# A change to a kernel

A Trainium2 kernel in raw Bass for eight cores. Each change is traced through the code before it is run; then its result is given, and at the end why.

## The inputs

From the reference program:

~~~python
D_MODEL = 2048
BATCH = 1
SEQ = 512
DEPTH = 1
GRID_W = 64
CTX_LEN = 256
EPS = 1e-6
NEG_INF = -1e30
NA_HEADS = 16
NA_HEAD_DIM = 64
NA_WIDTH = NA_HEADS * NA_HEAD_DIM
NA_WIN_H = 8
NA_WIN_W = 16
NA_QBLOCK_W = 16
NA_BAND_W = NA_QBLOCK_W + NA_WIN_W
NA_SCALE = NA_HEAD_DIM ** -0.5
MLA_HEADS = 8
MLA_NOPE_DIM = 128
MLA_ROPE_DIM = 64
MLA_V_DIM = 128
MLA_WIDTH = MLA_HEADS * MLA_V_DIM
MLA_Q_RANK = 768
MLA_KV_RANK = 512
MLA_Q_BLOCK = 128
MLA_SCALE = (MLA_NOPE_DIM + MLA_ROPE_DIM) ** -0.5
ROPE_THETA = 10000.0
PEER_HEADS = 8
PEER_N_KEYS = 128
PEER_N_EXPERTS = PEER_N_KEYS * PEER_N_KEYS
PEER_KEY_DIM = 256
PEER_TOPK = 16
PEER_TOKEN_BLOCK = 128
IN_SPLITS = (NA_WIDTH, NA_WIDTH, NA_WIDTH, MLA_Q_RANK, MLA_KV_RANK, MLA_ROPE_DIM, D_MODEL, D_MODEL)
IN_COLS = sum(IN_SPLITS)
kernel_name = 'hybrid_natten_mla_peer_dit_block'
_drawn_inputs = setup_inputs
def setup_inputs(seed: int = 0) -> dict:
    key = jax.random.key(seed)
    ks = jax.random.split(key, 24)
    f32 = jnp.float32
    L = DEPTH
    def nrm(k, shape, scale):
        return jax.random.normal(k, shape, f32) * scale
    def gain(k, shape):
        return 1.0 + 0.1 * jax.random.normal(k, shape, f32)
    return {
        'x': nrm(ks[0], (BATCH, SEQ, D_MODEL), 1.0),
        'c': nrm(ks[1], (BATCH, D_MODEL), 1.0),
        'ctx': nrm(ks[2], (BATCH, CTX_LEN, D_MODEL), 1.0),
        'c_ctx': nrm(ks[3], (D_MODEL,), 1.0),
        'w_ada': nrm(ks[4], (L, D_MODEL, 6 * D_MODEL), 0.5 * D_MODEL ** -0.5),
        'b_ada': nrm(ks[5], (L, 6 * D_MODEL), 0.01),
        'g_pre_mix': gain(ks[6], (L, D_MODEL)),
        'g_post_mix': gain(ks[7], (L, D_MODEL)),
        'g_pre_ffn': gain(ks[8], (L, D_MODEL)),
        'g_post_ffn': gain(ks[9], (L, D_MODEL)),
        'w_in': nrm(ks[10], (L, D_MODEL, IN_COLS), D_MODEL ** -0.5),
        'na_rpb': nrm(ks[11], (L, NA_HEADS, 2 * NA_WIN_H - 1, 2 * NA_WIN_W - 1), 0.1),
        'mla_g_q': gain(ks[12], (L, MLA_Q_RANK)),
        'mla_w_q_b': nrm(ks[13], (L, MLA_Q_RANK, MLA_HEADS * (MLA_NOPE_DIM + MLA_ROPE_DIM)), MLA_Q_RANK ** -0.5),
        'mla_g_kv': gain(ks[14], (L, MLA_KV_RANK)),
        'mla_w_kv_b': nrm(ks[15], (L, MLA_KV_RANK, MLA_HEADS * (MLA_NOPE_DIM + MLA_V_DIM)), MLA_KV_RANK ** -0.5),
        'w_branch_a': nrm(ks[16], (L, NA_WIDTH, D_MODEL), NA_WIDTH ** -0.5),
        'w_branch_b': nrm(ks[17], (L, MLA_WIDTH, D_MODEL), MLA_WIDTH ** -0.5),
        'w_out': nrm(ks[18], (L, D_MODEL, D_MODEL), D_MODEL ** -0.5),
        'peer_w_query': nrm(ks[19], (L, D_MODEL, PEER_HEADS * PEER_KEY_DIM), D_MODEL ** -0.5),
        'peer_subkeys': nrm(ks[20], (L, PEER_HEADS, 2, PEER_N_KEYS, PEER_KEY_DIM // 2), (PEER_KEY_DIM // 2) ** -0.5),
        'peer_u': nrm(ks[21], (L, PEER_N_EXPERTS, D_MODEL), D_MODEL ** -0.5),
        'peer_v': nrm(ks[22], (L, PEER_N_EXPERTS, D_MODEL), (PEER_HEADS * PEER_TOPK) ** -0.5),
    }
def setup_inputs(seed=0):
    import zlib
    import numpy as np
    out = dict(_drawn_inputs(seed))
    spreads = {}
    factors = {}
    for name, (base, spread) in spreads.items():
        noise = np.random.default_rng([zlib.crc32(name.encode()), seed]).standard_normal(out[name].shape)
        drawn = base * np.exp(spread * noise) if base else spread * noise
        out[name] = jnp.asarray(drawn.astype(out[name].dtype))
    for name, factor in factors.items():
        out[name] = (out[name] * factor).astype(out[name].dtype)
    return out
~~~

## The kernel

This version passes the check below. Parts that the changes do not touch are left out, as marked.

~~~python
import numpy as np
import concourse.bass as bass
from concourse import mybir
F32 = mybir.dt.float32
F32R = mybir.dt.float32r
U32 = mybir.dt.uint32
ALU = mybir.AluOpType
ACT = mybir.ActivationFunctionType
AX = mybir.AxisListType
NCORES = 8
P = 128
D = 2048
KD = D // P
OWN = 64
ROWS, GRID_W = 8, 64
COLS = GRID_W // NCORES
BAND = 24 * ROWS
CTX = 256
NKV = BAND + CTX
# ... lines 20 to 25 left out
RANK = 512
NRC = RANK // P
QRANK = 768
PAIRS = 8
# ... lines 30 to 40 stand in the diff
MOD_UNITS = tuple(KD // r for r in MOD_ROWS)
FILL = [("ada2", u) for u in range(ADA2)] + [("gt2_dve", u) for u in range(GT2_DVE)]
SIZE = {"mod0": 2048, "mod1": 2048, "mod2": 2048, "mod3": 1536, "ckv": 1024, "kpe": 1024, "ka": 2048, "va": 2048, "qa": 2048, "cq": 1536, "gate": 2048,
        "qb": 1536, "wkn": 2048, "wv": 1024, "wa": 2048, "wb": 2048, "wo": 2048, "wq": 2048, "gt2": 2048,
        "ada2": 2048, "gt2_dve": 2048}
def unit_order():
    units, fill = [], iter(FILL)
    def take(name, *ids):
        units.extend((name, i) for i in ids)
    def filler(n):
        units.extend(next(fill) for _ in range(n))
# ... lines 52 to 70 left out
    for i in range(3):
        take("qa", 2 * i, 2 * i + 1)
        take("ka", 5 + i)
        filler(2)
    take("qa", 6, 7)
    for i in range(4):
        take("va", i)
# ... lines 78 to 101 stand in the diff
    take("wa", *range(4, 8))
    take("wb", *range(4, 8))
    take("wo", *range(16))
    take("wq", *range(16))
    take("gt2", *range(GT2_UNITS))
    return units
NA_GATES = dict(zip((0, 2, 3, 4, 5, 6, 7, 8), range(8, 24, 2)))
ML_UNITS = [("gate", 24), ("gate", 26), ("gate", 28), ("gate", 30), ("wa", 0), ("wa", 2)]
UNITS = unit_order()
AT = {u: n for n, u in enumerate(UNITS)}
PE_UNITS = [u for u in UNITS if u not in FILL]
# ... lines 113 to 121 stand in the diff
        pe_free.append(max([PE_AT[u] + 1 for u in under if u in PE_AT], default=0))
        fill_free.append(max([FILL.index(u) + 1 for u in under if u not in PE_AT], default=0))
        places.append(at)
# ... lines 125 to 130 stand in the diff
FILL_CQ = 20
N_VEC = 58
VEC_B, VEC_PRE, VEC_GQ, VEC_GKV = 0, 32, 48, 54
U_SLOTS = V_SLOTS = 7
# ... lines 135 to 141 left out
def build(nc, a):
    m = {}
    def region(at, *spec):
        for name, shape, dt in spec:
            n = (4 * int(np.prod(shape[1:])) + 31) // 32 * 32
            m[name] = nc.alloc_sbuf_tensor_at(name, shape, dt, offset=at)
            at += n
        assert at <= nc.sbuf_usable_end, (spec[0][0], at, nc.sbuf_usable_end)
        return at
    fixed = region(16512,
                   ("ident", [P, P], F32), ("ones", [P, P], F32), ("halves", [P, P], F32),
                   ("iota", [P, 16], F32), ("vecs", [P, N_VEC], F32), ("cvec", [P, 2 * KD], F32), ("csig", [P, 2 * KD], F32),
                   ("csilu", [P, 2 * KD + 32], F32), ("c1", [P, KD], F32), ("mod1", [P, 32, 2], F32), ("scale1", [P, KD, 2], F32),
                   ("eps", [P, 1], F32), ("ckv_ss", [P, 8], F32), ("ckv_root", [P, 8], F32), ("ckv_rs", [P, 8], F32),
                   ("ss", [P, 8], F32), ("root", [P, 8], F32), ("rs", [P, 8], F32),
                   ("nmax", [P, 16], F32), ("nraw", [P, 4], F32), ("rsum", [P, 16], F32), ("rinv", [P, 16], F32),
# ... lines 158 to 165 stand in the diff
    region(rest_at, ("x_rest", [P, KD, TC - NKV], F32))
    assert kv_at + 16896 >= region(kv_at, ("sq", [P, 2, TC], F32), ("xsum", [P, TC], F32), ("xroot", [P, TC], F32), ("xrs", [P, TC], F32),
           ("mrow", [P, 384], F32))
    assert kv_at + 4 * PAIRS * NKV + 14336 >= region(
        kv_at + 16896, ("kpe", [P, NKV], F32), ("kpe_s", [P, NKV], F32), ("key_cos", [P, NKV], F32), ("key_sin", [P, NKV], F32))
    region(rest_at + 4096, ("qn", [P, 512], F32))
    region(rest_at, ("qz", [P, PAIRS, 2, OWN], F32), ("qa_sb", [P, 512], F32), ("cqn", [P, 384], F32), ("cqT", [P, 6, OWN], F32),
           ("qnT", [P, MPAIRS, P], F32), ("qpe", [P, MPAIRS, 64], F32),
# ... lines 174 to 185 stand in the diff
    pq_at = kv_at + 6 * 4096
    region(ckv_at, ("subk", [P, 16, P], F32), ("q_sb", [P, 2, 512], F32), ("qT", [P, 8, P], F32), ("sc", [P, 8, P], F32),
           ("cand", [P, 2, 256], F32), ("cand2", [P, 4, P], F32))
    region(x_at,
# ... lines 190 to 207 left out
    M = type("M", (), m)
    ps = nc.alloc_psum_tensor("ps", [P, 8, 512], F32)
    psf = ps[:, :, :].rearrange("p b n -> p (b n)")
    sem = nc.alloc_semaphore
    w_ld = [sem(f"w_loaded{i}") for i in range(W_SEMS)]
    unit_done = sem("unit_done")
# ... lines 214 to 221 stand in the diff
         "eps_ready", "c_sigmoid_ready", "c_silu_ready", "x_squares", "x_squares_added", "x_square_sums", "x_root_ready",
         "x_rs_ready", "x_normed", "mod_rows_ready", "mod_columns", "mod1_ready", "scale1_ready", "h_even_ready",
         "h_odd_ready", "h_own_ready"))
# ... lines 225 to 233 stand in the diff
     ml_rinv, ml_p, ml_t, ml_pT, ml_pv, ml_olat, ob_ok) = (sem(n) for n in (
         "na_bias_masked", "na_scores", "na_biased", "na_max_ready", "na_exp_ready", "na_rinv_ready", "na_probs",
# ... lines 236 to 249 stand in the diff
    half = lambda h: slice(OWN * h, OWN * h + OWN)
    def parts(k):
        return (M.x_kv[:, k, 0:BAND], 0), (M.x_kv[:, k, BAND:NKV], 1), (M.x_rest[:, k, :], 0)
    with nc.Block() as block:
        @block.sync
        def _(sp):
            sp.dma_start(M.cvec[:, :], a["cvec"]).then_inc(c_ld, 16)
            for g in range(MOD_GROUPS):
                ks = slice(4 * g, 4 * g + 4)
# ... lines 259 to 275 stand in the diff
            sp.dma_start(a["out"], M.out[:, :, :]).then_inc(out_st, 16)
            sp.wait_ge(out_st, 16)
        @block.gpsimd
        def _(pool):
            pool.memset(M.acc[:, :, :], 0.0).then_inc(acc_zero, 1)
            pool.wait_ge(acc_zero, 1)
            pool.memset(M.kpe[:, :], 0.0).then_inc(kpe_zero, 1)
            pool.dma_start(M.acc[0:1, 0:3, :].rearrange("p s n -> p (s n)"), a["b_ada2"]).then_inc(acc_ld, 16)
# ... lines 284 to 288 left out
            for t in range(OWN + 2):
                if t == N_EARLY:
                    pool.wait_ge(unit_done, done("gt2", GT2_UNITS - 1))
# ... lines 292 to 295 left out
                if t >= 2:
                    if t - 2 >= V_SLOTS:
                        pool.wait_ge(pv_ok, t - 2 - V_SLOTS + 1)
                    gather(t - 2, v_slot, v_ld, "peer_v")
        @block.scalar
        def _(act):
            for name in ("ones", "ident", "vecs", "halves", "iota", "own_rope", "swap"):
                act.dma_start(m[name][:], a[name]).then_inc(const_ld, 16)
            for name in ("key_cos", "key_sin"):
                act.dma_start(m[name][:, :], a[name]).then_inc(kt_ld, 16)
            act.wait_ge(c_ld, 16)
            act.activation(M.csig[:, :], M.cvec[:, :], ACT.Sigmoid).then_inc(csig_ok, 1)
            for k in range(KD):
# ... lines 309 to 313 left out
                act.activation(M.sq[:, k % 2, NKV:TC], M.x_rest[:, k, :], ACT.Square).then_inc(sq_ok, 1)
            act.wait_ge(ss_ok, 1)
            act.wait_ge(eps_ok, 1)
            act.activation(M.xroot[:, :], psf[:, 1024:1024 + TC], ACT.Sqrt, bias=M.eps[:, 0:1], scale=1.0 / D).then_inc(xroot_ok, 1)
            for g in range(MOD_GROUPS):
                k0, k1 = MOD_CHUNKS[g]
                act.wait_ge(unit_done, done(f"mod{g}", MOD_UNITS[g] - 1))
                if g:
                    act.wait_ge(cols_ok, g)
                act.activation(M.mrow[:, 0:64 * (k1 - k0)], ps[:, 7, 0:64 * (k1 - k0)], ACT.Copy).then_inc(rows_ok, 1)
# ... lines 324 to 330 left out
            act.wait_ge(unit_done, done("ckv", 7))
            for c in range(NCH):
                act.activation(M.ckv_tok[:, c, :], ps[:, c, :], ACT.Square, accum_out=M.ckv_ss[:, c:c + 1]).then_inc(ckv_sq, 1)
# ... lines 334 to 337 left out
            for c in range(NCH):
                act.activation(M.ckv_tok[:, c, :], ps[:, c, :], ACT.Copy, scale=M.ckv_rs[:, c:c + 1]).then_inc(ckv_ok, 1)
            def k_copy(b):
                act.wait_ge(unit_done, done("ka", b))
                act.activation(M.kT[:, b, :], ps[:, K_BANKS[b % 2], 0:NKV], ACT.Copy).then_inc(k_ok, 1)
# ... lines 343 to 347 left out
            act.wait_ge(unit_done, done("kpe", 0))
            act.dma_start(M.bias[:, :, :], a["bias"]).then_inc(na_ld, 16)
            act.dma_start(M.mask[:, :], a["mask"]).then_inc(na_ld, 16)
# ... lines 351 to 359 left out
            def v_copy(g):
                act.wait_ge(unit_done, done("va", 4 * g + 3))
                act.activation(M.val[:, :, 512 * g:512 * g + 512], ps[:, 1:4, :], ACT.Copy)
                act.activation(M.val_end[:, g, :], ps[:, 4, 0:256], ACT.Copy).then_inc(v_ok, 1)
            act.wait_ge(unit_done, done("qa", 7))
            act.activation(M.qa_sb[:, :], ps[:, 5, :], ACT.Copy).then_inc(qa_ok, 1)
            act.wait_ge(qa_t, 1)
            act.wait_ge(qz_zero, 1)
            for p in range(2):
                z = half(p)
                last = act.activation(M.qz[z, :, p, :].rearrange("p (h c) t -> p h c t", h=2),
                                      ps[z, 0, :].rearrange("p (c h t) -> p h c t", h=2, t=OWN), ACT.Copy, scale=NA_SCALE)
# ... lines 372 to 378 stand in the diff
            act.activation(M.cqn[:, :], ps[:, 6, 0:384], ACT.Copy, scale=M.rs[:, 0:1]).then_inc(cqn_ok, 1)
            act.wait_ge(cq_t, 1)
            for c in range(6):
                last = act.activation(M.cqT[:, c, :], ps[:, 0, P * (c % 3) + OWN * (c // 3):P * (c % 3) + OWN * (c // 3) + OWN], ACT.Copy,
                                      scale=M.vecs[:, VEC_GQ + c:VEC_GQ + c + 1])
            last.then_inc(cqT_ok, 1)
            act.wait_ge(unit_done, done("qb", 5))
            act.activation(M.qn[:, :], ps[:, 5, :], ACT.Copy).then_inc(qb_ok, 1)
            v_copy(1)
            def gate_copy(b):
                act.wait_ge(unit_done, done("gate", 8 * b + 7))
                act.activation(M.sg[:, b // 2, b % 2, :], ps[:, GATE_BANKS[b], :], ACT.Copy).then_inc(gate_ok, 1)
            act.wait_ge(q_t, 1)
# ... lines 392 to 397 stand in the diff
                act.activation(M.na_p[:, s % 2, :], ps[:, 6 * (s % 2), 0:NKV], ACT.Exp, bias=M.nmax[:, s:s + 1],
                               accum_out=M.rsum[:, s:s + 1]).then_inc(na_exp, 1)
            def na_pT_(s):
                act.wait_ge(na_t, s + 1)
                b = 3 + 2 * (s % 2)
                act.activation(M.na_pT[:, s % 2, 0:3, :], ps[:, b, 0:384].rearrange("p (c n) -> p c n", n=P), ACT.Copy)
                act.activation(M.na_pT[half(s % 4 // 2), s % 2, 3, :], ps[half(s % 4 // 2), b, 384:512], ACT.Copy).then_inc(na_pT, 1)
# ... lines 405 to 415 left out
            for c in range(MPAIRS):
                if c % 2:
                    act.wait_ge(unit_done, done("wkn", c // 2))
# ... lines 419 to 422 left out
            for s in range(MPAIRS + 3):
                if s == 4:
                    gate_copy(3)
                if s < MPAIRS:
# ... lines 427 to 429 left out
                    act.activation(M.ml_p[:, s % 2, :], psf[:, 1024 * (s % 2) + 64:1024 * (s % 2) + 64 + TC], ACT.Exp,
                                   bias=M.nmax[:, 8 + s:9 + s], scale=MLA_SCALE, accum_out=M.rsum[:, 8 + s:9 + s]).then_inc(ml_exp, 1)
# ... lines 432 to 437 left out
            for j in range(2):
                act.wait_ge(y_t, j + 1)
                for h in range(2):
                    last = act.activation(M.yT[:, 8 * j + 4 * h:8 * j + 4 * h + 4, :],
# ... lines 442 to 452 stand in the diff
                act.wait_ge(h2_t, j + 1)
                for h in range(2):
                    last = act.activation(M.h2T[:, 8 * j + 4 * h:8 * j + 4 * h + 4, :],
                                          ps[:, 4 + j, :].rearrange("p (c h t) -> p h c t", h=2, t=OWN)[:, h], ACT.Copy)
                last.then_inc(h2T_ok, 1)
            act.activation(M.h2_hi[:, :, :], M.h2[:, :, :], ACT.Copy).then_inc(h2_hi_ok, 1)
            act.activation(M.ident_r[:, :], M.ident[:, :], ACT.Copy).then_inc(ident_r_ok, 1)
            for j in range(2):
                act.wait_ge(unit_done, done("wq", 8 * j + 7))
                act.activation(M.q_sb[:, j, :], ps[:, 6 + j, :], ACT.Copy).then_inc(q_ok, 1)
# ... lines 463 to 466 left out
                act.activation(M.sc[:, 4 * j:4 * j + 4, :], ps[:, j, :].rearrange("p (c n) -> p c n", n=P), ACT.Copy
                               ).then_inc(sc_ok, 1)
            act.wait_ge(te_ok, 2)
            act.activation(M.tex[:, :, :], M.te[:, :, :], ACT.Exp).then_inc(tex_ok, 1)
            for b in range(OWN // BATCH):
                act.wait_ge(dsum_ok, b + 1)
# ... lines 473 to 479 stand in the diff
        def _(dve):
            dve.memset(M.eps[:, :], EPS).then_inc(eps_ok, 1)
            dve.memset(M.csilu[:, 2 * KD:], 0.0).then_inc(csilu_ok, 1)
# ... lines 483 to 487 left out
            for k in range(KD):
                dve.wait_ge(sq_ok, k + 1)
                dve.wait_ge(sq_sum, k + 1)
                dve.tensor_tensor(M.xsum[:, :], M.xsum[:, :], M.sq[:, k % 2, :], ALU.add).then_inc(sq_sum, 1)
# ... lines 492 to 495 left out
            def fill(n):
                for u in range(taken[0], taken[0] + n):
                    at, (k, section) = AT[FILL[u]], (u % KD, u // KD)
                    dve.wait_ge(w_ld[at % W_SEMS], 16 * (at // W_SEMS + 1))
                    if u:
                        dve.wait_ge(fill_used, u)
                    dve.scalar_tensor_tensor(M.acc[:, section, :], M.w[:, PLACE[at]:PLACE[at] + D], M.c1[:, k:k + 1],
                                             M.acc[:, section, :], ALU.mult, ALU.add).then_inc(fill_used, 1)
                taken[0] += n
            def x_normed(k0, k1):
                for k in range(k0, k1):
                    dve.tensor_tensor(M.x_kv[:, k, :], M.x_kv[:, k, :], M.xrs[:, 0:NKV], ALU.mult)
                    dve.tensor_tensor(M.x_rest[:, k, :], M.x_rest[:, k, :], M.xrs[:, NKV:TC], ALU.mult).then_inc(xn_ok, 1)
            dve.wait_ge(const_ld, 16 * 7)
            dve.wait_ge(csilu_ok, 3)
            dve.wait_ge(acc_ld, 16)
            x_normed(0, 2)
            for g in range(MOD_GROUPS):
# ... lines 514 to 518 left out
                for t in range(2):
                    dve.tensor_tensor(M.mod1[:, KD * t + k0:KD * t + k1, :].rearrange("p (j n) c -> p j n c", j=2),
                                      ps[:, 6, 0:64 * (k1 - k0)].rearrange("p (n t j r) -> p t j n r", t=2, j=2, r=32)[:, t, :, :, 0:2],
                                      M.vecs[:, VEC_B + KD * t + k0:VEC_B + KD * t + k1].rearrange("p (j n) -> p j n", j=2)
                                      .unsqueeze(3).to_broadcast([P, 2, (k1 - k0) // 2, 2]), ALU.add).then_inc(mod1_ok, 1)
                dve.wait_ge(mod1_ok, 2 * g + 2)
                dve.scalar_tensor_tensor(M.scale1[:, k0:k1, :], M.mod1[:, KD + k0:KD + k1, :], 1.0,
                                         M.vecs[:, VEC_PRE + k0:VEC_PRE + k1].unsqueeze(2).to_broadcast([P, k1 - k0, 2]),
                                         ALU.add, ALU.mult).then_inc(scale1_ok, 1)
# ... lines 528 to 535 left out
            dve.tensor_copy(M.h_own[:, :, :], M.x_kv[:, :, 0:OWN]).then_inc(h_own_ok, 1)
# ... lines 537 to 540 left out
            def rope(out, src, tmp, cos, sin, mul, mul_n, ok):
                x1, x2 = src[:, :, 0:32], src[:, :, 32:64]
# ... lines 543 to 548 left out
                dve.tensor_tensor(out[:, :, 32:64], out[:, :, 32:64], tmp[1], ALU.add).then_inc(ok, 1)
            dve.wait_ge(unit_done, done("kpe", 0))
            dve.wait_ge(kpe_zero, 1)
            dve.tensor_copy(M.kpe[half(0), :], ps[half(0), 6, 0:NKV])
            dve.tensor_copy(M.kpe[half(1), 0:TC - NKV], ps[half(1), 6, 0:TC - NKV]).then_inc(kpe_ok, 1)
            dve.memset(M.qz[:, :, :, :], 0.0).then_inc(qz_zero, 1)
            fill(FILL_KPT)
            dve.wait_ge(kpe_ok, 1)
            dve.wait_ge(kt_ld, 32)
            dve.tensor_tensor(M.kpT[:, :], M.kpe[:, :], M.key_cos[:, :], ALU.mult)
            dve.wait_ge(kp_t, 1)
            dve.tensor_tensor(M.kpe_s[:, :], ps[:, 6, 0:NKV], M.key_sin[:, :], ALU.mult).then_inc(kp_mul, 1)
            dve.wait_ge(kp_mul, 1)
            dve.tensor_tensor(M.kpT[:, :], M.kpT[:, :], M.kpe_s[:, :], ALU.add).then_inc(kpT_ok, 1)
            dve.wait_ge(na_ld, 32)
            dve.tensor_tensor(M.bias[:, :, :], M.bias[:, :, :], M.mask[:, :].unsqueeze(1).to_broadcast([P, PAIRS, BAND]),
                              ALU.add).then_inc(bm_ok, 1)
            fill(FILL_CQ)
            dve.wait_ge(root_ok, 1)
            dve.reciprocal(M.rs[:, 0:1], M.root[:, 0:1]).then_inc(rs_ok, 1)
            fill(ADA2 + GT2_EARLY - taken[0])
            dve.wait_ge(unit_done, done("qb", 5))
# ... lines 571 to 577 stand in the diff
                dve.wait_ge(rinv, n)
                dve.tensor_scalar(p, p, M.rinv[:, col:col + 1], None, ALU.mult).then_inc(probs, 1)
            dve.wait_ge(bm_ok, 1)
            for s in range(PAIRS + 2):
                if s < PAIRS:
                    b = 6 * (s % 2)
                    dve.wait_ge(na_s, s + 1)
                    dve.tensor_tensor(ps[:, b, 0:BAND], ps[:, b, 0:BAND], M.bias[:, s, :], ALU.add).then_inc(na_add, 1)
                    dve.wait_ge(na_add, s + 1)
                    dve.tensor_reduce(M.nmax[:, s:s + 1], ps[:, b, 0:NKV], AX.X, ALU.max, negate=True).then_inc(na_max, 1)
                    softmax_norm(M.na_p[:, s % 2, :], na_exp, s + 1, s, na_rinv, na_p)
                if s >= 2:
                    dve.wait_ge(na_pv, s - 1)
# ... lines 591 to 593 left out
            for s in range(MPAIRS + 3):
# ... lines 595 to 601 left out
                if 2 <= s < MPAIRS + 2:
                    dve.wait_ge(ml_pv, s - 1)
                    dve.tensor_tensor(M.olat[:, s % 2, :, :], ps[:, 7, :].rearrange("p (r n) -> p r n", n=P),
                                      M.vecs[:, VEC_GKV:VEC_GKV + NRC].unsqueeze(2).to_broadcast([P, NRC, P]), ALU.mult
                                      ).then_inc(ml_olat, 1)
                if s >= 3:
# ... lines 608 to 616 stand in the diff
            dve.tensor_copy(M.shift2[:, :, :], ps[:, 5:7, :]).then_inc(conv_ok, 1)
            dve.wait_ge(sig_ok, 1)
            for j in range(2):
                dve.wait_ge(unit_done, done("wb", 4 * j + 3))
                for i in range(2):
                    dve.tensor_tensor(M.sg[:, i, j, :], M.sg[:, i, j, :], ps[:, BRANCH_BANKS[j][i], :], ALU.mult).then_inc(y_part, 1)
                dve.wait_ge(y_part, 2 * j + 2)
                dve.tensor_tensor(M.y[:, j, :], M.sg[:, 0, j, :], M.sg[:, 1, j, :], ALU.add).then_inc(y_ok, 1)
# ... lines 625 to 628 left out
            dve.wait_ge(root_ok, 2)
            dve.reciprocal(M.rs[:, 1:2], M.root[:, 1:2]).then_inc(rs_ok, 1)
            dve.wait_ge(rs_ok, 2)
            dve.wait_ge(conv_ok, 3)
            dve.scalar_tensor_tensor(M.zn[:, :, :], ps[:, 2:4, :], M.rs[:, 1:2], M.g1[:, :, :], ALU.mult, ALU.mult).then_inc(zn_ok, 1)
            dve.wait_ge(zn_ok, 1)
            dve.tensor_tensor(M.x1[:, :, :], M.xo[:, :, :], M.zn[:, :, :], ALU.add).then_inc(x1_ok, 1)
            dve.wait_ge(root_ok, 3)
            dve.reciprocal(M.rs[:, 2:3], M.root[:, 2:3]).then_inc(rs_ok, 1)
            dve.wait_ge(rs_ok, 3)
            dve.scalar_tensor_tensor(M.h2[:, :, :], M.x1[:, :, :], M.rs[:, 2:3], M.scale2[:, :, :], ALU.mult, ALU.mult).then_inc(h2n_ok, 1)
            dve.wait_ge(h2n_ok, 1)
            dve.tensor_tensor(M.h2[:, :, :], M.h2[:, :, :], M.shift2[:, :, :], ALU.add).then_inc(h2_ok, 1)
            dve.wait_ge(h2_hi_ok, 1)
            dve.tensor_tensor(M.h2_lo[:, :, :], M.h2[:, :, :], M.h2_hi[:, :, :].bitcast(F32), ALU.subtract).then_inc(h2_lo_ok, 1)
# ... lines 644 to 710 left out
            def weigh(b):
                ts = slice(BATCH * b, BATCH * b + BATCH)
                dve.wait_ge(gelu_ok, b + 1)
                diagonal = M.wz[:, :, :].rearrange("p t s -> p (t s)")[:, BATCH * b * (OWN + 1):(BATCH * (b + 1) - 1) * (OWN + 1) + 1:OWN + 1]
                dve.tensor_tensor(diagonal, M.eact[:, ts], M.gateT[:, ts], ALU.mult).then_inc(wz_ok, 1)
            dve.wait_ge(gateT_ok, 1)
            dve.wait_ge(wz_zero, 1)
            for t in range(OWN):
                dve.wait_ge(u_ld[t % U_SLOTS], 16 * (t // U_SLOTS + 1))
                for j in range(2):
# ... lines 721 to 724 left out
                    dve.scalar_tensor_tensor(rows, rows, 1.0, psf[:, 512 * b:512 * b + 1024], ALU.mult, ALU.mult,
                                             accum_out=M.dots[:, t, j:j + 1]).then_inc(dot_ok, 1)
                if t % BATCH == BATCH - 1:
                    dve.wait_ge(dot_ok, 2 * t + 2)
                    ts = slice(t - BATCH + 1, t + 1)
                    dve.tensor_tensor(M.dsum[:, ts], M.dots[:, ts, 0], M.dots[:, ts, 1], ALU.add).then_inc(dsum_ok, 1)
                if t % BATCH == 0 and t:
# ... lines 732 to 737 stand in the diff
                    last.then_inc(gt2_rows_ok, 1)
                if t in (GT2_AT + 4, GT2_AT + 8):
                    j = (t - GT2_AT) // 4 - 1
                    dve.wait_ge(gt2_mm, j + 1)
                    dve.tensor_tensor(M.gate2[:, j, :], ps[:, 2 + j, :], M.gate2[:, j, :], ALU.mult).then_inc(gate2_ok, 1)
            weigh(OWN // BATCH - 1)
            dve.wait_ge(root_ok, 4)
            dve.reciprocal(M.rs[:, 3:4], M.root[:, 3:4]).then_inc(rs_ok, 1)
            dve.wait_ge(rs_ok, 4)
            dve.wait_ge(gate2_ok, 2)
            dve.scalar_tensor_tensor(M.zn[:, :, :], ps[:, 0:2, :], M.rs[:, 3:4], M.gate2[:, :, :], ALU.mult, ALU.mult).then_inc(f_n, 1)
            dve.wait_ge(f_n, 1)
            dve.tensor_tensor(M.out[:, :, :], M.x1[:, :, :], M.zn[:, :, :], ALU.add).then_inc(out_ok, 1)
        @block.tensor
        def _(pe):
            def w_ready(name, i):
                n = AT[name, i]
                pe.wait_ge(w_ld[n % W_SEMS], 16 * (n // W_SEMS + 1))
                return M.w[:, PLACE[n]:PLACE[n] + SIZE[name]]
            def rows(bank, name, i, xT, k0, first, last, width=512):
# ... lines 758 to 763 left out
                t.then_inc(unit_done, 1)
            def mod_unit(g, i):
# ... lines 766 to 774 left out
                t.then_inc(unit_done, 1)
# ... lines 776 to 788 left out
            def ckv_unit(u):
# ... lines 790 to 796 left out
                t.then_inc(unit_done, 1)
            def kpe_unit():
# ... lines 799 to 802 left out
                t.then_inc(unit_done, 1)
            pe.wait_ge(sq_sum, KD + 1)
            pe.wait_ge(const_ld, 16 * 7)
            pe.matmul(ps[:, 2, :], M.ones[:, :], M.xsum[:, 0:512], start=True, stop=True)
            pe.matmul(ps[:, 3, 0:TC - 512], M.ones[:, :], M.xsum[:, 512:TC], start=True, stop=True).then_inc(ss_ok, 1)
# ... lines 808 to 837 left out
            def k_block(b):
# ... lines 839 to 846 left out
                t.then_inc(unit_done, 1)
            def ckvT(r):
                if r >= 2:
                    pe.wait_ge(ckvT_ok, r - 1)
                for c in range(NCH):
                    at = 512 * (1 + 2 * (r % 2)) + P * c
# ... lines 853 to 862 left out
            pe.matmul(ps[:, 6, 0:NKV], M.swap[:, :], M.kpe[:, :], start=True, stop=True).then_inc(kp_t, 1)
# ... lines 864 to 870 left out
            def square_sum(col, bank):
                pe.matmul(ps[:, bank, 0:1], M.halves[:, :], M.ss[:, col:col + 1], start=True, stop=True).then_inc(ssum_mm, 1)
            def v_unit(n):
# ... lines 874 to 883 left out
                t.then_inc(unit_done, 1)
            def qb_unit(i):
# ... lines 886 to 891 left out
                t.then_inc(unit_done, 1)
# ... lines 893 to 907 left out
            pe.wait_ge(qa_ok, 1)
            pe.wait_ge(k_ok, PAIRS)
            for c in range(4):
                t = pe.transpose(ps[:, 0, P * c:P * c + P], M.qa_sb[:, P * c:P * c + P], M.ident[:, :])
            t.then_inc(qa_t, 1)
            for i in range(2, 4):
                v_unit(i)
# ... lines 915 to 921 stand in the diff
            v_unit(5)
            pe.wait_ge(cqn_ok, 1)
            pe.wait_ge(qz_ok, 1)
            for c in range(3):
                t = pe.transpose(ps[:, 0, P * c:P * c + P], M.cqn[:, P * c:P * c + P], M.ident[:, :])
            t.then_inc(cq_t, 1)
            pe.wait_ge(root_ok, 1)
            pe.wait_ge(cqT_ok, 1)
# ... lines 930 to 939 left out
            pe.wait_ge(qb_ok, 1)
            pe.wait_ge(v_ok, 2)
            for c in range(MPAIRS):
                t = pe.transpose(ps[:, 1, P * c:P * c + P], M.qn[:, P * c:P * c + P], M.ident[:, :])
            t.then_inc(q_t, 1)
            pe.wait_ge(qp_ok, 1)
            for c in range(MPAIRS):
# ... lines 947 to 953 stand in the diff
                    pe.matmul(ps[:, 6 * (s % 2), 0:NKV], M.qz[:, s, :, :].rearrange("p h t -> p (h t)"), M.kT[:, s, :],
                              start=True, stop=True).then_inc(na_s, 1)
                if s in NA_GATES:
                    gate_unit(NA_GATES[s])
                    gate_unit(NA_GATES[s] + 1)
                if 1 <= s <= PAIRS:
                    q = s - 1
                    pe.wait_ge(na_p, q + 1)
                    if q >= 2:
                        pe.wait_ge(na_pT, q - 1)
# ... lines 964 to 967 left out
                if s >= 2:
                    q = s - 2
                    pe.wait_ge(na_pT, q + 1)
                    if q == 0:
                        pe.wait_ge(qnT_ok, 1)
# ... lines 973 to 980 left out
                    t.then_inc(na_pv, 1)
            for c in range(MPAIRS):
# ... lines 983 to 987 left out
                t.then_inc(unit_done if c % 2 else abs_mm, 1)
            pe.wait_ge(na_o, PAIRS)
            for s in range(MPAIRS + 3):
# ... lines 991 to 1029 left out
                if s >= 3:
# ... lines 1031 to 1035 left out
                        pe.wait_ge(ob_ok, q)
                    for h in range(2):
                        for r in range(NRC):
                            t = pe.matmul(ps[:, 6, 256 + OWN * h:256 + OWN * h + OWN], wv[:, r, h, :],
# ... lines 1040 to 1050 stand in the diff
                for c in range(4):
                    t = pe.transpose(ps[:, bank, P * c:P * c + P], x[:, j, P * c:P * c + P], M.ident[:, :])
                t.then_inc(sem_done, 1)
            mod2_rows(0, 2)
# ... lines 1055 to 1062 left out
            pe.wait_ge(y_ok, 1)
# ... lines 1064 to 1067 left out
            pe.wait_ge(yT_ok, 1)
            pe.wait_ge(conv_ok, 3)
            rows(2, "wo", 0, M.yT, 0, True, False)
            rows(2, "wo", 1, M.yT, 2, False, False)
            pe.wait_ge(y_ok, 2)
            transposed(M.y, 1, 6, y_t)
            rows(2, "wo", 2, M.yT, 4, False, False)
            rows(2, "wo", 3, M.yT, 6, False, False)
            pe.wait_ge(yT_ok, 2)
            for i in range(4, 8):
# ... lines 1078 to 1086 stand in the diff
                transposed(M.h2, j, 4 + j, h2_t)
            pe.wait_ge(subk_ld, 16)
            for j in range(2):
                for i in range(8):
                    pe.wait_ge(h2T_ok, i // 4 + 1)
                    rows(6 + j, "wq", 8 * j + i, M.h2T, 2 * i, i == 0, i == 7)
                pe.wait_ge(q_ok, j + 1)
                pe.wait_ge(root_ok, 3)
                transposed(M.q_sb, j, 2 + j, pq_t)
                pe.wait_ge(qT_ok, j + 1)
                for c in range(4):
                    for h in range(2):
                        head = 4 * j + 2 * (c // 2) + h
# ... lines 1100 to 1113 stand in the diff
                for i in range(2):
                    t = pe.matmul(ps[half(i), 4 + x + 2 * i, 0:OWN], sel[half(i), :, :].rearrange("p c e -> p (c e)"),
                                  M.ident[half(i), half(i)], start=True, stop=True)
# ... lines 1117 to 1132 left out
            def add_rows(t):
                pe.wait_ge(wz_ok, t // BATCH + 1)
                pe.wait_ge(v_ld[t % V_SLOTS], 16 * (t // V_SLOTS + 1))
                for j in range(2):
                    for h in range(2):
                        at = 1024 * j + 512 * h
                        last = pe.matmul(ps[half(h), j, :], M.wz[:, t, :], v_slot[t % V_SLOTS][:, at:at + 512],
                                         start=(t == 0), stop=(t == OWN - 1))
                last.then_inc(pv_ok, 1)
            pe.wait_ge(ident_r_ok, 1)
            pe.wait_ge(h2_lo_ok, 1)
            pe.wait_ge(gateT_ok, 1)
            for t in range(OWN):
                spread(t, 0)
# ... lines 1147 to 1153 stand in the diff
                                         start=True, stop=True)
                    last.then_inc(gt2_mm, 1)
                if t > BATCH:
# ... lines 1157 to 1163 stand in the diff
def core_tokens(c):
    own = list(range(COLS * c, COLS * c + COLS))
    start = min(max(COLS * c - 8, 0), GRID_W - BAND // ROWS)
    band = [x for x in range(start, start + BAND // ROWS) if x not in own]
# ... lines 1168 to 1213 left out
def core_arrays(core, x, ctx, na_rpb):
    own, band, rest = core_tokens(core)
    index = lambda t: t[:, 0] * GRID_W + t[:, 1]
# ... lines 1217 to 1221 left out
    still = np.stack([np.ones((CTX, 32)), np.zeros((CTX, 32))]).astype(np.float32)
# ... lines 1223 to 1259 left out
~~~

## The check

Each version is built for the chip and then run in the instruction-level simulator with its race detector on. The run must end, and the outputs must be finite and agree with the reference within bounds. A version can fail by a data race, a semaphore race, a deadlock, NaN or inf, wrong values, a read of memory that it has not written, or a refusal by the build. The simulator fills memory that was never written with NaN and refuses most reads of bytes that still belong to an earlier tile. The race detector takes semaphore waits and drains, with what follows from them, as order. Queue order serves between TensorE's matmuls and transposes, except in the row-tile case below; on another engine it does not order a compute instruction's write after an earlier compute instruction's read, whatever the distance. It also counts as data races, when nothing orders them, two engines on one PSUM bank and 32-partition quadrant, reads included; two matmuls from different row tiles of one tiling mode into one bank and quadrant; and two Pool instructions in which different Q7 cores both read or both write the same 16 partitions, the cores being counted from each operand's start partition. A wait on an engine's compute instruction covers its earlier compute instructions. Most reads of SBUF or PSUM bytes last written under another tensor's name are refused, padding included.

## Change 1, to the kernel above

~~~diff
--- before.py
+++ after.py
@@ -30,11 +30,11 @@
 MPAIRS = 4
 NEXP = 16384
 ADA2, GT2_DVE = 48, 8
-GT2_EARLY, GT2_MID = 2, 4
+GT2_EARLY = 6
 GT2_UNITS = KD - GT2_DVE
 GT2_LATE = 2
-RING = 16384
-W_SEMS = 12
+RING, RING_ALL = 16384, 24576
+W_SEMS = 13
 MOD_CHUNKS = ((0, 2), (2, 6), (6, 10), (10, 16))
 MOD_GROUPS = len(MOD_CHUNKS)
 MOD_ROWS = (4, 2, 2, 1)
@@ -78,24 +78,23 @@
         filler(3)
         take("cq", 2 * i, 2 * i + 1)
     take("va", 4)
+    filler(2)
     take("gate", 0, 1, 2, 3)
-    filler(1)
+    filler(2)
     take("va", 5)
-    filler(1)
+    filler(2)
     take("qb", 0, 1, 2, 3)
     take("va", 6)
-    filler(1)
+    filler(2)
     take("qb", 4, 5)
     take("gate", 4, 5)
     take("va", 7)
-    filler(1)
     take("gate", *range(6, 24))
     take("wkn", 0, 1)
     for s in range(7):
         if s < len(ML_UNITS):
             name, i = ML_UNITS[s]
             take(name, i, i + 1)
-            filler(1 if s < GT2_DVE - GT2_MID else 0)
         if s >= 3:
             take("wv", s - 3)
     take("wb", *range(4))
@@ -113,9 +112,11 @@
 PE_AT = {u: n for n, u in enumerate(PE_UNITS)}
 def ring_places():
     at, places, pe_free, fill_free = 0, [], [], []
+    last_fill, first_gt2 = max(AT[u] for u in FILL), AT["gt2", 0]
     for n, (name, _) in enumerate(UNITS):
         size = SIZE[name]
-        if at + size > RING:
+        late = last_fill < n < first_gt2
+        if at + size > (RING_ALL if late else RING):
             at = 0
         under = [UNITS[m] for m in range(n) if places[m] < at + size and at < places[m] + SIZE[UNITS[m][0]]]
         under += UNITS[max(n - W_SEMS, 0):max(n - W_SEMS + 1, 0)]
@@ -125,6 +126,7 @@
         at += size
     return places, pe_free, fill_free
 PLACE, PE_FREE, FILL_FREE = ring_places()
+FIRST_LATE = UNITS[[at + SIZE[u[0]] > RING for at, u in zip(PLACE, UNITS)].index(True)]
 FILL_CKV = 12
 FILL_KPE = 3
 FILL_KPT = 12
@@ -158,8 +160,9 @@
                    ("own_rope", [P, 2, 32], F32), ("swap", [P, P], F32),
                    ("h_own", [P, KD, OWN], F32))
     ring = fixed
-    acc_at = region(ring, ("w", [P, RING], F32))
-    ckv_at = region(acc_at, ("acc", [P, 4, D], F32))
+    ckv_at = region(ring, ("w", [P, RING_ALL], F32))
+    acc_at = ring + 4 * RING
+    assert ckv_at == region(acc_at, ("acc", [P, 4, D], F32))
     kv_at = region(ckv_at, ("ckv_tok", [P, NCH, RANK], F32), ("ckvT", [P, NRC, TC], F32), ("kpT", [P, NKV], F32))
     x_at = region(kv_at, ("kT", [P, PAIRS, NKV], F32), ("val", [P, 3, 1024], F32), ("val_end", [P, 2, 256], F32))
     rest_at = region(x_at, ("x_kv", [P, KD, NKV], F32))
@@ -174,12 +177,13 @@
            ("qpe_t", [P, 2, MPAIRS, 32], F32), ("qpT", [P, MPAIRS, P], F32),
            ("bias", [P, PAIRS, BAND], F32), ("mask", [P, BAND], F32))
     vec_at = region(x_at, ("oaT", [P, PAIRS, OWN], F32), ("obT", [P, 8, OWN], F32), ("sg", [P, 2, 2, 512], F32))
-    assert rest_at >= region(vec_at, ("na_p", [P, 2, NKV], F32), ("na_pT", [P, 2, 4, P], F32))
+    assert vec_at + 8192 >= region(vec_at, ("na_p", [P, 2, NKV], F32), ("na_pT", [P, 2, 4, P], F32))
     region(kv_at, ("q_abs", [P, MPAIRS, NRC, P], F32), ("ml_p", [P, 2, TC], F32), ("ml_pT", [P, 2, NCH, P], F32),
            ("olat", [P, 2, NRC, P], F32))
-    row_at = region(vec_at, ("g1", [P, 2, 512], F32), ("scale2", [P, 2, 512], F32), ("gate2", [P, 2, 512], F32),
-                    ("xo", [P, 2, 512], F32), ("shift2", [P, 2, 512], F32))
-    sel_at = region(row_at, ("gt2_rows", [P, 512], F32))
+    row_at = region(vec_at, ("g1", [P, 2, 512], F32), ("scale2", [P, 2, 512], F32))
+    assert rest_at >= region(row_at, ("mod_rows", [P, 4, 512], F32))
+    region(rest_at, ("shift2", [P, 2, 512], F32), ("gate2", [P, 2, 512], F32), ("xo", [P, 2, 512], F32))
+    sel_at = region(rest_at + 15360, ("gt2_rows", [P, 512], F32))
     region(vec_at + 4 * 4096, ("out", [P, 2, 512], F32))
     region(kv_at, ("y", [P, 2, 512], F32), ("yT", [P, KD, OWN], F32), ("zn", [P, 2, 512], F32), ("x1", [P, 2, 512], F32),
            ("h2", [P, 2, 512], F32), ("h2T", [P, KD, OWN], F32))
@@ -214,8 +218,8 @@
     u_ld = [sem(f"u_rows_loaded{i}") for i in range(U_SLOTS)]
     v_ld = [sem(f"v_rows_loaded{i}") for i in range(V_SLOTS)]
     x_ld = [sem(f"x_loaded{g}") for g in range(MOD_GROUPS)]
-    (c_ld, const_ld, kt_ld, acc_zero, acc_ld, fill_used, na_ld, c_stage_ld, subk_ld, out_st) = (sem(n) for n in (
-        "c_loaded", "consts_loaded", "key_tables_loaded", "sums_cleared", "sums_seeded", "filler_added",
+    (c_ld, const_ld, kt_ld, acc_zero, acc_ld, fill_used, acc_mm, mod_rows_ok, na_ld, c_stage_ld, subk_ld, out_st) = (sem(n) for n in (
+        "c_loaded", "consts_loaded", "key_tables_loaded", "sums_cleared", "sums_seeded", "filler_added", "filler_reduced", "filler_rows",
         "na_inputs_loaded", "late_inputs_loaded", "subkeys_loaded", "out_stored"))
     (eps_ok, csig_ok, csilu_ok, sq_ok, sq_sum, ss_ok, xroot_ok, xrs_ok, xn_ok, rows_ok, cols_ok, mod1_ok, scale1_ok,
      h_even, h_odd, h_own_ok) = (sem(n) for n in (
@@ -225,9 +229,9 @@
     (ckv_sq, ckv_root_ok, ckv_rs_ok, ckv_ok, kpe_zero, kpe_ok, ckv_t, ckvT_ok, kp_t, kp_mul, kpT_ok, k_ok, v_ok, conv_mm, conv_ok) = (sem(n) for n in (
          "ckv_squares", "ckv_root", "ckv_rs", "ckv_normed", "key_rope_cleared", "key_rope_copied", "ckv_transposed",
          "ckvT_ready", "key_rope_swapped", "key_rope_parts", "kpT_ready", "k_ready", "v_ready", "mod2_rows", "mod2_copied"))
-    (qa_ok, qa_t, qz_zero, qz_ok, cq_sq, ssum_mm, root_ok, rs_ok, cqn_ok, cq_t, cqT_ok, qb_ok, q_t, qnT_ok, qp_mul, qp_ok,
+    (qa_ok, qa_t, qz_zero, qz_ok, sq_ready, ssum_mm, root_ok, rs_ok, cqn_ok, cq_t, cqT_ok, qb_ok, q_t, qnT_ok, qp_mul, qp_ok,
      qp_t, qpT_ok, gate_ok, sig_ok) = (sem(n) for n in (
-         "qa_copied", "qa_transposed", "qz_cleared", "qz_ready", "cq_squares", "square_sums", "roots", "rs_ready", "cq_normed",
+         "qa_copied", "qa_transposed", "qz_cleared", "qz_ready", "row_squares", "square_sums", "roots", "rs_ready", "cq_normed",
          "cq_transposed", "cqT_ready", "qb_copied", "qn_transposed", "qnT_ready", "q_rope_parts", "q_rope_ready",
          "q_rope_transposed", "qpT_ready", "gates_copied", "gates_ready"))
     (bm_ok, na_s, na_add, na_max, na_exp, na_rinv, na_p, na_t, na_pT, na_pv, na_o, abs_mm, abs_ok, ml_s, ml_raw, ml_max, ml_exp,
@@ -236,14 +240,14 @@
          "na_transposed", "na_probsT", "na_values", "na_out", "q_absorbed", "q_abs_ready", "ml_scores", "ml_max_raw",
          "ml_max_ready", "ml_exp_ready", "ml_rinv_ready", "ml_probs", "ml_transposed", "ml_probsT", "ml_latent_values",
          "ml_latent_copied", "ml_out"))
-    (y_part, y_ok, y_t, yT_ok, z_sq, zn_ok, x1_ok, x1_sq, h2_ok, h2n_ok, h2_hi_ok, h2_lo_ok, h2_t, h2T_ok, gt2_rows_ok, gt2_mm, gate2_ok) = (
-        sem(n) for n in ("branches_gated", "y_ready", "y_transposed", "yT_ready", "z_squares", "z_normed", "x1_ready",
-                         "x1_squares", "h2_ready", "h2_normed", "h2_hi_ready", "h2_lo_ready", "h2_transposed", "h2T_ready", "gate2_rows", "gate2_spread", "gate2_ready"))
+    (y_part, y_ok, y_t, yT_ok, zn_ok, x1_ok, h2_ok, h2n_ok, h2_hi_ok, h2_lo_ok, h2_t, h2T_ok, gt2_rows_ok, gt2_mm, gate2_ok) = (
+        sem(n) for n in ("branches_gated", "y_ready", "y_transposed", "yT_ready", "z_normed", "x1_ready",
+                         "h2_ready", "h2_normed", "h2_hi_ready", "h2_lo_ready", "h2_transposed", "h2T_ready", "gate2_rows", "gate2_spread", "gate2_ready"))
     (q_ok, pq_t, qT_ok, sc_mm, sc_ok, tk, te_ok, tex_ok, sel_ok, sel_t, idx_ok, gateT_ok, wz_zero, ident_r_ok, bc, dot_ok,
-     dsum_ok, gelu_ok, wz_ok, pv_ok, f_sq, f_n, out_ok) = (sem(n) for n in (
+     dsum_ok, gelu_ok, wz_ok, pv_ok, f_n, out_ok) = (sem(n) for n in (
          "query_copied", "query_transposed", "queryT_ready", "key_scores", "key_scores_copied", "topk_step", "top_scores_ready",
          "top_exp_ready", "choice_ready", "choice_transposed", "expert_rows_ready", "expert_gates_ready", "weights_cleared",
-         "ident_r_ready", "h2_rows_spread", "dots_ready", "dots_added", "gelu_ready", "weights_ready", "rows_added", "ffn_squares",
+         "ident_r_ready", "h2_rows_spread", "dots_ready", "dots_added", "gelu_ready", "weights_ready", "rows_added",
          "ffn_normed", "out_ready"))
     def done(unit, i):
         return PE_AT[unit, i] + 1
@@ -259,17 +263,19 @@
                 sp.dma_start(M.x_kv[:, ks, :], a["x_kvT"][:, ks, :]).then_inc(x_ld[g], 16)
                 sp.dma_start(M.x_rest[:, ks, :], a["x_restT"][:, ks, :]).then_inc(x_ld[g], 16)
             for n, (name, i) in enumerate(UNITS):
+                if (name, i) == FIRST_LATE:
+                    sp.wait_ge(mod_rows_ok, 4)
                 if PE_FREE[n]:
                     sp.wait_ge(unit_done, PE_FREE[n])
                 if FILL_FREE[n]:
                     sp.wait_ge(fill_used, FILL_FREE[n])
                 sp.dma_start(M.w[:, PLACE[n]:PLACE[n] + SIZE[name]], a[name][i]).then_inc(w_ld[n % W_SEMS], 16)
-                if (name, i) == ("wa", 0):
-                    sp.wait_ge(na_pv, PAIRS)
+                if (name, i) == ("wb", 0):
+                    sp.wait_ge(unit_done, done("wkn", 1))
                     for t in ("g1", "scale2", "gate2", "xo"):
                         sp.dma_start(m[t][:, :, :], a[t]).then_inc(c_stage_ld, 16)
                     sp.dma_start(M.gt2_rows[:, :], a["b_gt2"]).then_inc(c_stage_ld, 16)
-                if (name, i) == ("wa", 7):
+                if (name, i) == ("wo", 3):
                     sp.wait_ge(ml_pv, MPAIRS)
                     sp.dma_start(M.subk[:, :, :], a["subk"]).then_inc(subk_ld, 16)
             sp.wait_ge(out_ok, 1)
@@ -372,7 +378,7 @@
             last.then_inc(qz_ok, 1)
             v_copy(0)
             act.wait_ge(unit_done, done("cq", 7))
-            act.activation(M.cqn[:, :], ps[:, 6, 0:384], ACT.Square, accum_out=M.ss[:, 0:1]).then_inc(cq_sq, 1)
+            act.activation(M.cqn[:, :], ps[:, 6, 0:384], ACT.Square, accum_out=M.ss[:, 0:1]).then_inc(sq_ready, 1)
             act.wait_ge(ssum_mm, 1)
             act.activation(M.root[:, 0:1], ps[:, 5, 0:1], ACT.Sqrt, bias=M.eps[:, 0:1], scale=1.0 / QRANK).then_inc(root_ok, 1)
             act.wait_ge(rs_ok, 1)
@@ -392,6 +398,9 @@
             act.activation(M.qnT[:, :, :], ps[:, 1, :].rearrange("p (c n) -> p c n", n=P), ACT.Copy).then_inc(qnT_ok, 1)
             act.wait_ge(qp_t, 1)
             act.activation(M.qpT[:, :, :], ps[:, 2, :].rearrange("p (c n) -> p c n", n=P), ACT.Copy).then_inc(qpT_ok, 1)
+            for s in range(4):
+                act.wait_ge(acc_mm, s + 1)
+                act.activation(M.mod_rows[:, s, :], ps[:, 3 + s, :], ACT.Copy).then_inc(mod_rows_ok, 1)
             gate_copy(0)
             def na_exp_(s):
                 act.wait_ge(na_max, s + 1)
@@ -442,11 +451,11 @@
                                           ps[:, 5 + j, :].rearrange("p (c h t) -> p h c t", h=2, t=OWN)[:, h], ACT.Copy)
                 last.then_inc(yT_ok, 1)
             act.wait_ge(unit_done, done("wo", 15))
-            act.activation(M.zn[:, :, :], ps[:, 2:4, :], ACT.Square, accum_out=M.ss[:, 1:2]).then_inc(z_sq, 1)
+            act.activation(M.zn[:, :, :], ps[:, 2:4, :], ACT.Square, accum_out=M.ss[:, 1:2]).then_inc(sq_ready, 1)
             act.wait_ge(ssum_mm, 2)
             act.activation(M.root[:, 1:2], ps[:, 0, 0:1], ACT.Sqrt, bias=M.eps[:, 0:1], scale=1.0 / D).then_inc(root_ok, 1)
             act.wait_ge(x1_ok, 1)
-            act.activation(M.h2[:, :, :], M.x1[:, :, :], ACT.Square, accum_out=M.ss[:, 2:3]).then_inc(x1_sq, 1)
+            act.activation(M.h2[:, :, :], M.x1[:, :, :], ACT.Square, accum_out=M.ss[:, 2:3]).then_inc(sq_ready, 1)
             act.wait_ge(ssum_mm, 3)
             act.activation(M.root[:, 2:3], ps[:, 1, 0:1], ACT.Sqrt, bias=M.eps[:, 0:1], scale=1.0 / D).then_inc(root_ok, 1)
             for j in range(2):
@@ -473,7 +482,7 @@
                 ts = slice(BATCH * b, BATCH * b + BATCH)
                 act.activation(M.eact[:, ts], M.dsum[:, ts], ACT.Gelu).then_inc(gelu_ok, 1)
             act.wait_ge(pv_ok, OWN)
-            act.activation(M.zn[:, :, :], ps[:, 0:2, :], ACT.Square, accum_out=M.ss[:, 3:4]).then_inc(f_sq, 1)
+            act.activation(M.zn[:, :, :], ps[:, 0:2, :], ACT.Square, accum_out=M.ss[:, 3:4]).then_inc(sq_ready, 1)
             act.wait_ge(ssum_mm, 4)
             act.activation(M.root[:, 3:4], ps[:, 2, 0:1], ACT.Sqrt, bias=M.eps[:, 0:1], scale=1.0 / D).then_inc(root_ok, 1)
         @block.vector
@@ -571,7 +580,7 @@
             rope(M.qpe, ps[:, 6, 0:256].rearrange("p (c n) -> p c n", n=64), [M.qpe_t[:, i] for i in range(2)],
                  M.own_rope[:, 0, :].unsqueeze(1).to_broadcast([P, MPAIRS, 32]),
                  M.own_rope[:, 1, :].unsqueeze(1).to_broadcast([P, MPAIRS, 32]), qp_mul, 1, qp_ok)
-            fill(GT2_MID - GT2_EARLY)
+            fill(GT2_DVE - GT2_EARLY)
             def softmax_norm(p, exp, n, col, rinv, probs):
                 dve.wait_ge(exp, n)
                 dve.reciprocal(M.rinv[:, col:col + 1], M.rsum[:, col:col + 1]).then_inc(rinv, 1)
@@ -608,9 +617,8 @@
                     dve.wait_ge(unit_done, done("wv", s - 3))
                     dve.tensor_copy(M.obT[:, 2 * (s - 3):2 * (s - 3) + 2, :],
                                     ps[:, 6, 256:384].rearrange("p (h t) -> p h t", t=OWN)).then_inc(ob_ok, 1)
-                if GT2_MID + s < GT2_DVE:
-                    fill(1)
             dve.wait_ge(c_stage_ld, 16 * 5)
+            dve.tensor_tensor(M.gt2_rows[:, :], M.gt2_rows[:, :], M.mod_rows[:, 3, :], ALU.add).then_inc(gt2_rows_ok, 1)
             dve.wait_ge(conv_mm, 1)
             dve.tensor_tensor(M.g1[:, :, :], ps[:, 2:4, :], M.g1[:, :, :], ALU.mult).then_inc(conv_ok, 1)
             dve.wait_ge(conv_mm, 2)
@@ -732,6 +740,7 @@
                     weigh(t // BATCH - 1)
                 if t == GT2_AT:
                     dve.wait_ge(unit_done, done("gt2", GT2_UNITS - 1))
+                    dve.wait_ge(gt2_rows_ok, 1)
                     for q in range(4):
                         r = slice(32 * q, 32 * q + 1)
                         last = dve.tensor_tensor(M.gt2_rows[r, :], M.gt2_rows[r, :], ps[r, 3, :], ALU.add)
@@ -915,7 +924,7 @@
                 own_unit(6, "cq", 2 * i, 384)
                 own_unit(6, "cq", 2 * i + 1, 384)
             v_unit(4)
-            pe.wait_ge(cq_sq, 1)
+            pe.wait_ge(sq_ready, 1)
             square_sum(0, 5)
             for i in range(4):
                 gate_unit(i)
@@ -947,7 +956,14 @@
                 for h in range(2):
                     t = pe.matmul(ps[half(h), 2, P * c:P * c + P], M.qpe[:, c, :], M.ident[:, :], start=True, stop=True)
             t.then_inc(qp_t, 1)
+            for s in range(4):
+                pe.wait_ge(fill_used, min(KD * (s + 1), len(FILL)))
+                for q in range(4):
+                    t = pe.matmul(ps[32 * q:32 * q + 32, 3 + s, :], M.ones[:, 0:32], M.acc[:, s, 512 * q:512 * q + 512], start=True, stop=True)
+                t.then_inc(acc_mm, 1)
             for s in range(PAIRS + 2):
+                if s == 0:
+                    pe.wait_ge(mod_rows_ok, 4)
                 if s < PAIRS:
                     if s >= 2:
                         pe.wait_ge(na_exp, s - 1)
@@ -1040,11 +1056,10 @@
                                           M.olat[:, q % 2, r, half(h)], start=(r == 0), stop=(r == NRC - 1))
                     t.then_inc(unit_done, 1)
             def mod2_rows(section, bank):
-                pe.wait_ge(fill_used, KD * (section + 1))
                 for j in range(2):
                     for h in range(2):
-                        at = 1024 * j + 512 * h
-                        t = pe.matmul(ps[half(h), bank + j, :], M.ones[:, 0:OWN], M.acc[:, section, at:at + 512],
+                        q = 32 * (2 * j + h)
+                        t = pe.matmul(ps[half(h), bank + j, :], M.ident[:, q:q + 1].to_broadcast([P, OWN]), M.mod_rows[:, section, :],
                                       start=True, stop=True)
                 t.then_inc(conv_mm, 1)
             def transposed(x, j, bank, sem_done):
@@ -1078,9 +1093,9 @@
                 rows(2, "wo", i, M.yT, 2 * i, False, i == 7)
             for i in range(8):
                 rows(3, "wo", 8 + i, M.yT, 2 * i, i == 0, i == 7)
-            pe.wait_ge(z_sq, 1)
+            pe.wait_ge(sq_ready, 2)
             square_sum(1, 0)
-            pe.wait_ge(x1_sq, 1)
+            pe.wait_ge(sq_ready, 3)
             square_sum(2, 1)
             pe.wait_ge(h2_ok, 1)
             for j in range(2):
@@ -1100,14 +1115,11 @@
                         t = pe.matmul(ps[half(h), j, P * c:P * c + P], M.qT[:, 4 * j + c, half(h)], M.subk[:, 2 * head + c % 2, :],
                                       start=True, stop=True)
                 t.then_inc(sc_mm, 1)
-            pe.wait_ge(fill_used, len(FILL))
-            for q in range(4):
-                pe.matmul(ps[32 * q:32 * q + 1, 3, :], M.ones[:, 0:1], M.acc[:, 3, 512 * q:512 * q + 512], start=True, stop=False)
             def gt2_unit(i):
                 w, k = w_ready("gt2", i), GT2_DVE + i
                 for q in range(4):
                     t = pe.matmul(ps[32 * q:32 * q + 1, 3, :], M.c1[:, k:k + 1], w[:, 512 * q:512 * q + 512],
-                                  start=False, stop=(k == KD - 1))
+                                  start=(i == 0), stop=(k == KD - 1))
                 t.then_inc(unit_done, 1)
             def choice(x, sel):
                 pe.wait_ge(sel_ok, x + 1)
@@ -1147,7 +1159,7 @@
                 spread(t, 1)
                 if t in (GT2_AT + 3, GT2_AT + 7):
                     j = (t - GT2_AT) // 4
-                    pe.wait_ge(gt2_rows_ok, 1)
+                    pe.wait_ge(gt2_rows_ok, 2)
                     for h in range(2):
                         q = 32 * (2 * j + h)
                         last = pe.matmul(ps[half(h), 2 + j, :], M.ident[:, q:q + 1].to_broadcast([P, OWN]), M.gt2_rows[:, :],
@@ -1157,7 +1169,7 @@
                     add_rows(t - BATCH - 1)
             for t in range(OWN - BATCH - 1, OWN):
                 add_rows(t)
-            pe.wait_ge(f_sq, 1)
+            pe.wait_ge(sq_ready, 4)
             square_sum(3, 2)
 def row_form(x):
     return np.ascontiguousarray(x.reshape(OWN, 2, 2, 512).transpose(2, 0, 1, 3).reshape(P, 2, 512))
~~~

### Trace

1. The diff in order.
   - Constants: `GT2_EARLY = 6`, `GT2_MID` gone, `RING_ALL = 24576`, `W_SEMS = 13`.
   - Unit order: fillers move ahead of the ML loop.
   - `ring_places`: units between the last filler and `gt2` 0 may lie up to 24576.
   - SBUF: `w` covers `acc`; new `mod_rows`; `shift2`, `gate2`, `xo` and `gt2_rows` move.
   - Semaphores: `acc_mm` and `mod_rows_ok` added; four square semaphores become `sq_ready`.
   - SP: a wait at `FIRST_LATE`; the staging DMAs move to `wb` 0 and `wo` 3.
   - ACT: four copies into `mod_rows`.
   - DVE: fills end after the rope; `gt2_rows` gets an early add.
   - PE: acc reduction into banks 3 to 6; `mod2_rows` reads `mod_rows`; the first `gt2` unit carries `start`.

2. Filler count. Removed: 1+1+1+1 before the gates and four in the ML loop, 8. Added: 2+2+2+2, 8. `FILL` stays at 56. DVE reaches 48+6 = 54, then `fill(GT2_DVE - GT2_EARLY)` adds 2, making 56. PE waits for min(16(s+1), 56) = 16, 32, 48, 56. The counts agree.

3. Do the tuples match their names? The first has 12 handles and 12 strings, the `y_part` tuple 15 and 15, and `f_sq` leaves with `ffn_squares`. `sq_ready` is incremented only by ACT, 1 to 4 in queue order, each followed by an `ssum_mm` wait. `gt2_rows_ok` is incremented only by DVE, and its second increment follows a wait for 1. No mixed increments.

4. Does the overlay fit? `acc` is 4*2048*4 = 32768 bytes; `w` beyond `RING` is 8192*4 = 32768. The assert holds and `ckv_at` does not move. Is `acc` overwritten while still read? The first unit past `RING` is `FIRST_LATE`, before which SP does `wait_ge(mod_rows_ok, 4)`. The fourth ACT copy waits `acc_mm` 4, which follows the last acc matmul. SP issues later loads afterwards, and `w` bytes are read only after their own load. Closed.

5. Can that SP wait block its own producer? After the last filler come `qb` 4,5, `gate` 4,5, `va` 7, `gate` 6,7: 2*1536 + 5*2048 = 13312 elements. The reduction stands after these on PE: `unit_done` order is that of `PE_UNITS`, and the NA loop starts at gate 8. So `FIRST_LATE` must be `gate` 8 or later, which needs the last filler to end at or below 16384-13312 = 3072.
   The phase before the `cq` loop is a multiple of 2048 once the run of 2048-sized units has wrapped. In units of 512 elements, start 16 gives: `cq` loop ends 3, 21, 10, 28; `va` 4 ends 32; fillers 4, 8; gates 24; fillers 32; `va` 5 4; fillers 12; `qb` 3 ends 24; `va` 6 28; fillers 32, then 4. Gate 7 then ends at 30 and gate 8 is `FIRST_LATE`: no cycle. Start 20 gives the same end. Start 24 ends at 8, gate 7 would reach 34, and SP would wait before loading it: a cycle. Start 0 ends at 21 and also cycles. The starting phase depends on the unit-order lines left out (52 to 70), so no failure can be shown; this is the open risk.

6. Can the fillers stall? DVE fill 54 needs units loaded before `qb` 4; the last two follow the rope, which needs only `qb` 5, and they are loaded before `qb` 4. PE waits 56 after `qp_ok`, so DVE goes on freely. With `W_SEMS` 13, unit n also waits for the user of n-13, so each `w_ld` stays unambiguous.

7. Banks 3 to 6 at the reduction. Banks 3 and 4: `v_copy(1)` is covered by `v_ok` 2. Bank 5: `qb_ok`. Bank 6: the rope's reads are covered by `qp_ok`. Gate group 0 is not yet copied out; banks 0 to 6 are in use around it (transposes 0, 1, 2; values 1 to 4; `qb` 5, 6), which leaves bank 7, though `GATE_BANKS` is not printed. The four outputs per section sit in different quadrants, where the Trainium skill's PSUM page bounds a `first_mm` clear to the bank and the quadrants written. The ACT copy of bank 3+s waits `acc_mm` s+1, and the NA loop waits `mod_rows_ok` 4 before reusing the banks.

8. Values. `ones[:, 0:32]` puts the sum of `acc[:, s, 512q:...]` in all rows of quadrant q, so all 128 rows of `mod_rows` are written. `mod2_rows` picks row 32(2j+h), columns 1024j+512h: the old result. `gt2_rows` becomes `b_gt2` + section 3, then + bank 3 rows. `start=(i == 0)` starts each of four quadrants once. The sum is unchanged.

9. Layout from `x_at`: `vec_at` = +12288. `na_p` 3584 + `na_pT` 4096 = 7680, within 8192. `mod_rows` spans `vec_at`+8192 to +16384 = `x_at`+28672 = `rest_at`, exactly allowed. It covers old `x_kv` bytes, whose PE readers (`ckv`, `kpe`, `ka` and `va` units) precede `qp_t`, which ACT awaited.
   At `rest_at`: `shift2` 0 to 4096 over `qz`; `gate2` to 8192; `xo` to 12288 over `cqT`, `qnT`, `qpe`. `qpT` lies at 13312 to 15360, untouched. `gt2_rows` at 15360 to 17408 lies over `bias`.
   `sel_at` moves up to `rest_at`+17408; what follows is left out, so its total cannot be formed.

10. Is the earlier staging DMA ordered? SP waits `done("wkn", 1)`. PE matmuls complete in program order by the Trainium skill's TensorE page, so `qnT`, `qpe`, `na_p` and `na_pT` reads are over. The bias adds precede `na_p`, on which PE waited. `shift2` is written after `conv_mm`, later than the `qz` reads. `subk` still waits `ml_pv` 4; `wv` 3 is loaded before `wo` 3, so no cycle.

11. DVE's early `gt2_rows` add reads `mod_rows`: DVE passed `na_s` 1, which PE raised after `mod_rows_ok` 4. `b_gt2` is in by `c_stage_ld` 80. `gt2` units stay below `RING`, and the `wq` units placed late are consumed before expert rows exist, so gathers over the old acc bytes meet no live unit.

12. Weighing. No printed line yields a race, a stale read or a wrong value. The riskiest new access is the `w` load over `acc`, closed by `sp.wait_ge(mod_rows_ok, 4)`; the remaining doubt is where `FIRST_LATE` falls, with `gate` 8 the safe case, and the unseen sizes after `sel_at`. The forecast is a pass.

Verdict before the run: it passes the check (chance of passing: 73 in 100).

### Result

The version deadlocked.

~~~text
DeadlockException: Deadlock detected!
simulate(): machine quiescent with 65 timeline(s) still parked — deadlock:
  core 0 I-1497: parked on SemWait { wait: SyncWait { sync_type: semaphore, id: 113, ant_name: Some("unit_done"), wait_mode: sem_ge_imm, wait_value: Some(89), wait_reg: None }, receive_overhead_ns: 8 }
  core 0 I-2042: parked on SemWait { wait: SyncWait { sync_type: semaphore, id: 196, ant_name: Some("na_scores"), wait_mode: sem_ge_imm, wait_value: Some(1), wait_reg: None }, receive_overhead_ns: 7 }
[cut]
~~~

## Trying a fix

Step 5's cycle: 89 is `done("va", 7)`, awaited by ACT's `v_copy(1)`; DVE wants `na_scores` 1. The rest is cut, but `FIRST_LATE` likely lies at `gate` 4, 5 or `va` 7. `late` must begin after `gate` 7, the last unit before the reduction.

~~~diff
--- before.py
+++ after.py
@@ -116,5 +116,5 @@
     for n, (name, _) in enumerate(UNITS):
         size = SIZE[name]
-        late = last_fill < n < first_gt2
+        late = max(last_fill, AT["gate", 7]) < n < first_gt2
         if at + size > (RING_ALL if late else RING):
             at = 0
~~~

Every unit through `gate` 7 now stays inside `RING`, so SP can load all that PE consumes before `acc_mm`, and `FIRST_LATE` is `gate` 8 or later whatever the starting phase. Overlap waits are recomputed from the new places; sizes and semaphores do not change. The remaining risk is a fault that the deadlock hid: the overlays of `mod_rows` and the staged inputs, or gathers beside late units, whose layout is partly left out. A pass is likely. Chance of passing: 80 in 100.

The patched version passed the check.

The pass confirms that the cycle is gone; the patched version was not run on a chip. The patch cures the fault: `late` now starts at `gate` 8, whatever the left-out starting phase. The units between the last filler and `gate` 8 may no longer lie beyond `RING`. The try's three positions follow from the message: ACT had passed its wait for `done("qb", 5)` and was parked on `done("va", 7)`, so SP stopped after `qb` 5 and no later than `va` 7. Which of the three it was depends on the left-out unit-order lines, and the line that would show SP itself is cut from the message. No other printed place needs mending.

## Why change 1 failed

The deciding rule comes from the code: SP loads in order, so a wait between two loads must not need any load behind it. Before the change `acc` had its own region and every unit wrapped at `RING`, so SP had no wait on the reduction. A chip would hang too: the Trainium skill's page on debugging hangs lists an unsatisfiable set of semaphore waits as a cause.

The trace in hindsight. Step 5 named the right cycle, then miscounted the ring. It took the `cq` loop as three fillers and two `cq` units. The printed indentation puts `take("va", i)`, `filler(3)` and `take("cq", 2 * i, 2 * i + 1)` in one body, so each trip also holds a `va` unit: 22 steps of 512 elements, not 18.

Recounted for the eight starting phases that are multiples of 4, only start 0 makes `gate` 8 the first late unit. Start 4 gives `gate` 7, 8 gives `va` 7, 12 and 16 give `gate` 5, 20 gives `gate` 4, 24 gives `qb` 5 and 28 gives `qb` 4. Seven of eight deadlock, and starts 8, 12, 16 and 20 fit the printed message. Step 5's claims that starts 16 and 20 are safe and that start 0 cycles are all wrong. Start 24 does cycle, but not as step 5 says: the last filler ends at 28, not 8, and the first late unit is `qb` 5, not gate 7.

Steps 4 and 12 then closed the overlay on `sp.wait_ge(mod_rows_ok, 4)`. That wait protects `acc`, but nothing printed tied `FIRST_LATE` to `gate` 8 or later; the patched version does.

To carry over. When a change puts a wait in the load queue at a computed position, list every load that the awaited producers need first and check that the code forces the position after all of them. Recount ring offsets with each loop's whole body.
